# A change to a kernel

A Trainium2 kernel in raw Bass. Each change is traced through the code before it is run; then its result is given, and at the end why.

## The inputs

From the reference program:

~~~python
D_MODEL = 1024
BATCH = 1
SEQ = 256
DEPTH = 2
N_MEM = 256
RMS_EPS = 1e-6
MAX_POS_OFFSET = 1024
MASK_VALUE = -1e30
SSM_GROUPS = 32
SSM_GROUP_CH = 16
SSM_WIDTH = SSM_GROUPS * SSM_GROUP_CH
SSM_STATE = 64
MLA_HEADS = 8
MLA_Q_RANK = 512
MLA_KV_RANK = 256
MLA_NOPE = 64
MLA_ROPE = 32
MLA_V = 64
MLA_WIDTH = MLA_HEADS * MLA_V
ROPE_THETA = 10000.0
Q_BLOCK = 128
HG_HEADS = 4
HG_DK = 128
HG_DV = 128
HG_WIDTH = HG_HEADS * HG_DK
HG_CHUNK = 64
X_HEADS = 4
X_HEAD_DIM = 128
X_WIDTH = X_HEADS * X_HEAD_DIM
D_FF = -(-(8 * D_MODEL) // (3 * 256)) * 256
N_BRANCH = 3
IN_SPLITS = [SSM_WIDTH, MLA_Q_RANK, MLA_KV_RANK, MLA_ROPE,
             HG_HEADS * HG_DK, HG_HEADS * HG_DK, HG_HEADS * HG_DV, HG_HEADS * HG_DV,
             N_BRANCH * D_MODEL]
D_IN = sum(IN_SPLITS)
HEAD_DIM = 64
A_HEADS = 8
A_KV = 1
A_WINDOW = 128
A_QBLOCK = 128
B_HEADS = 8
B_KV = 2
CMP_LEN = 32
CMP_STRIDE = 16
CMP_HIDDEN = 256
SLC_LEN = 64
SLC_TOPN = 8
WIN_LEN = 512
B_QBLOCK = 128
C_HEADS = 16
def setup_inputs(seed=0):
    out = dict(first_inputs(seed))
    for name, value in second_inputs(seed + 1).items():
        if name != "x":
            out[name + "_2"] = value
    return out
def setup_inputs(seed=0):
    import zlib
    import numpy as np
    out = dict(_drawn_inputs(seed))
    spreads = {}
    factors = {'ssm_lam_re': 64.0,
     'ssm_lam_im': 3.712,
     'ssm_b_re': 5.275,
     'ssm_b_im': 5.169,
     'ssm_c_re': 5.256,
     'ssm_c_im': 5.194,
     'ssm_log_step': 3.943,
     'mla_q_norm': 8.0,
     'mla_kv_norm': 4.61,
     'norm_cross': 7.441,
     'norm_mem': 4.862,
     'b_ada_2': 8.0,
     'norm_g_2': 8.0,
     'a_sinks_2': 22.211,
     'cmp_pe_k_2': 8.0,
     'cmp_w1_k_2': 5.437,
     'cmp_w2_k_2': 5.116,
     'cmp_pe_v_2': 8.0,
     'final_g_2': 7.38}
    for name, (base, spread) in spreads.items():
        noise = np.random.default_rng([zlib.crc32(name.encode()), seed]).standard_normal(out[name].shape)
        drawn = base * np.exp(spread * noise) if base else spread * noise
        out[name] = __import__('jax').numpy.asarray(drawn.astype(out[name].dtype))
    for name, factor in factors.items():
        out[name] = (out[name] * factor).astype(out[name].dtype)
    return out
~~~

## The kernel

This version passes the check below. Parts that the changes do not touch are left out, as marked.

~~~python
from contextlib import ExitStack
import itertools
import math
import numpy as np
import concourse.bass as bass
from concourse import mybir
F32 = mybir.dt.float32
I32 = mybir.dt.int32
U8 = mybir.dt.uint8
ALU = mybir.AluOpType
ACT = mybir.ActivationFunctionType
AXX = mybir.AxisListType.X
P = 128
S = 256
TT = S // P
D = 1024
KT = D // P
DEPTH = 2
# ... lines 19 to 36 left out
QK = NOPE + ROPE
# ... lines 38 to 42 left out
HALF = 64
# ... lines 44 to 46 left out
CMP_N, CMP_L, CMP_S, CMP_H = 15, 32, 16, 256
# ... lines 48 to 79 left out
    at, cols, n = {}, [], 0
    for name, a in parts.items():
        at[name] = (n, n + a.shape[1])
# ... lines 83 to 97 left out
class Jobs:
    def __init__(self, names, work_done, work_free, bank, first=0):
        self.at = {n: first + i for i, n in enumerate(names)}
# ... lines 101 to 105 left out
    def begin(self, pe, name, early=False):
        n = self.at[name]
        if early:
            self.begun.add(n)
        else:
            while self.next in self.begun:
                self.next += 1
            assert n == self.next, (name, n, self.next)
            self.next += 1
        if n >= len(self.free):
            pe.wait_ge(self.free[n % len(self.free)], n // len(self.free))
        return self.bank(n % len(self.free))
    def full(self, eng, name):
        n = self.at[name]
        eng.wait_ge(self.done, n + 1)
        return self.bank(n % len(self.free))
    def evacuated(self, eng, name):
        n = self.at[name]
        eng.wait_ge(self.free[n % len(self.free)], n // len(self.free) + 1)
    def release(self, ins, name):
        ins.then_inc(self.free[self.at[name] % len(self.free)], 1)
class Ring:
    def __init__(self, pieces, landed, done, ring):
        self.pieces, self.landed, self.done, self.ring = pieces, landed, done, ring
        self.at = {p[0]: i for i, p in enumerate(pieces)}
        assert len(self.at) == len(pieces)
    def start(self, eng, n):
        _, src, kt, cols, _, _ = self.pieces[n]
        dst = self.ring[:, n % RING, 0:kt * cols].rearrange("p (k n) -> p k n", k=kt)
        if len(src) == 1:
            eng.dma_start(dst, src[0]).then_inc(self.landed[n % RING], 16)
        else:
            half = cols // 2
            eng.dma_start(dst[:, :, 0:half], src[0]).then_inc(self.landed[n % RING], 16)
            eng.dma_start(dst[:, :, half:cols], src[1]).then_inc(self.landed[n % RING], 16)
    def landed_first(self, eng):
        eng.wait_ge(self.landed[0], 16)
# ... lines 143 to 154 left out
    def arrived(self, eng, key):
        n = self.at[key]
        dmas = sum(p[5] for p in self.pieces[n % RING:n + 1:RING])
        eng.wait_ge(self.landed[n % RING], 16 * dmas)
        _, _, kt, cols, _, _ = self.pieces[n]
        return self.ring[:, n % RING, 0:kt * cols].rearrange("p (k n) -> p k n", k=kt)
class Weights:
    def __init__(self, ring, stage):
        self.ring, self.stage = ring, stage
    def arrived(self, eng, key):
        return self.ring.arrived(eng, f"{self.stage} {key}")
# ... lines 166 to 171 left out
class Chain:
    def __init__(self, eng, step):
        self.eng, (self.sem, self.count) = eng, step
    def __call__(self, ins):
        ins.then_inc(self.sem, 1)
        self.count[0] += 1
        self.eng.wait_ge(self.sem, self.count[0])
class Attention:
    def __init__(self, units, jobs, ojobs, sems, probs, turned, stats, ident, base=0):
        self.u, self.jobs, self.ojobs = units, jobs, ojobs
        self.negmax_ready, self.rows_ready = sems
        self.probs, self.turned, self.stats, self.ident = probs, turned, stats, ident
        self.steps = len(units) + LAG + 1
        self.base = base
# ... lines 186 to 192 stand in the diff
            u["wait"](pe)
            for t in range(TT):
# ... lines 195 to 200 stand in the diff
            b = self.jobs.begin(pe, f"{u['name']} turned")
            pe.wait_ge(self.rows_ready, self.base + j + 1)
            for t in range(TT):
                for s in range(-(-u["keys"][t] // P)):
                    n = min(P, u["keys"][t] - s * P)
                    ins = nc.tensor.transpose(b[0:n, s * S + t * P:s * S + (t + 1) * P],
                                              self.probs[:, j % PROBS, t, s * P:s * P + n], self.ident)
            ins.then_inc(self.jobs.done, 1)
        if 0 <= i - LAG - 1 < len(self.u):
            j = i - LAG - 1
            u = self.u[j]
            ojob, half, first, last = u["out"]
            if half == 0 and first:
                self.obank = self.ojobs.begin(pe, ojob)
            b = self.obank[:, half * S:half * S + S]
            self.jobs.evacuated(pe, f"{u['name']} turned")
            if "v_wait" in u:
                u["v_wait"](pe)
            vs = u["v"]
            for s, v in enumerate(vs):
                n = v.shape[0]
                t0 = P if s and u["keys"][0] <= P else 0
                ins = nc.tensor.matmul(b[:, t0:S], v, self.turned[0:n, j % 2, s, t0:S],
                                       start=first and s == 0, stop=last and s == len(vs) - 1)
            if half == u["halves"] - 1 and last:
                ins.then_inc(self.ojobs.done, 1)
# ... lines 227 to 286 left out
                    ins = nc.vector.tensor_scalar(row, row, inv[:, t:t + 1], u["gate"][:, t:t + 1], ALU.mult, ALU.mult)
# ... lines 288 to 298 left out
    def __init__(self, units, jobs, ojobs, sems, psum, scratch, stats, ident, base=0):
        self.u, self.jobs, self.ojobs, self.psum = units, jobs, ojobs, psum
# ... lines 301 to 308 left out
        at = 768 * (i % (PAIR_LAG + 1)) + (128 * h if t == 0 else 256 + 256 * h)
        return self.probs[:, at:at + n]
    def column(self, i, s):
        at = 768 * (i % 2) + 512 * s
# ... lines 313 to 320 left out
    def pe(self, nc, pe, i):
        if 0 <= i - PAIR_LAG - 1 < len(self.u):
            self.outputs(nc, pe, i - PAIR_LAG - 1)
        if i < len(self.u):
            self.scores(nc, pe, (i,))
        if 0 <= i - PAIR_LAG < len(self.u):
            self.turn(nc, pe, i - PAIR_LAG)
    def outputs(self, nc, pe, j):
        u = self.u[j]
        ojob, first, last = u["out"]
# ... lines 331 to 350 left out
        for at in range(last + 1):
# ... lines 352 to 451 left out
                    ins = nc.vector.tensor_scalar(row, row, inv[:, h, t:t + 1], u["gate"](h)[:, t:t + 1], ALU.mult,
                                                  ALU.mult)
# ... lines 454 to 458 left out
        ojob, first, last = u["out"]
# ... lines 460 to 465 left out
def pair_jobs(units, fill=None):
# ... lines 467 to 475 left out
def tensor_helpers(nc, pe, jobs, ojobs, ring, m):
    ones, ident = m["const"]("ones"), m["const"]("ident")
    def close(ins):
        ins.then_inc(jobs.done, 1)
# ... lines 480 to 486 left out
    def sum_squares_after(name, source, squares, before, summed, nth, outputs, between=None):
# ... lines 488 to 499 left out
    def transposed(name, pieces, c0, src, kt, widths=(P, P), ready=None, tile_ready=None,
                   wait_tile=None):
        b = jobs.begin(pe, name)
        w = [ring.arrived(pe, p) for p in pieces]
        tile = src if callable(src) else lambda k: src[:, k, :]
        if ready:
            pe.wait_ge(*ready)
        for n, width in enumerate(widths):
            for k in range(kt):
                if wait_tile and n == 0:
                    wait_tile(k)
                if tile_ready and n == 0:
                    pe.wait_ge(tile_ready[0], tile_ready[1] + k + 1)
                ins = nc.tensor.matmul(b[0:width, n * S:n * S + S],
                                       w[k // 4][:, k % 4, c0[n]:c0[n] + width], tile(k),
                                       start=k == 0, stop=k == kt - 1)
        close(ins)
    def natural(name, pieces, src, kt, tiles, c0=0, width=512):
        b = jobs.begin(pe, name)
        w = [ring.arrived(pe, p) for p in pieces]
        for n, t in enumerate(tiles):
            for k in range(kt):
                ins = nc.tensor.matmul(b[:, n * S:n * S + width], src[:, k, t * P:(t + 1) * P],
                                       w[k // 4][:, k % 4, c0:c0 + width], start=k == 0, stop=k == kt - 1)
        close(ins)
# ... lines 525 to 554 left out
    at = ROWS["b_ada"][0] + 4 * n
# ... lines 556 to 560 left out
    link(V.scalar_tensor_tensor(out=t, in0=r, scalar=-0.5 / n, in1=r, op0=ALU.mult, op1=ALU.mult))
    link(V.scalar_tensor_tensor(out=t, in0=total, scalar=n * EPS, in1=t, op0=ALU.add, op1=ALU.mult))
    return V.scalar_tensor_tensor(out=r, in0=t, scalar=1.5, in1=r, op0=ALU.add, op1=ALU.mult)
def add_squares(V, dve, link, squares, summed, pair, before):
# ... lines 565 to 569 left out
    dve.sem_inc(summed, 1)
# ... lines 571 to 573 left out
def attention_jobs(units, fill=None):
    names = []
# ... lines 576 to 584 stand in the diff
HG_VISITS = [(("ql0",), ("128", "0")), (("ql1", "kvl"), ("64", "32")), (("krope", "hi0"), ("16", "8")),
             (("hi1", "hg0"), ("4", "2")), (("hg1", "u0"), ("1",))]
GROUP = 4
GROUPS = NPAIR // GROUP
SSM_STEPS = ["bu 0", "u1", "hg out", "gate 0", "hg square", "gate 1", "gate 2", "bu 1", "out 0", "gate 3", "gate 4",
             "bu 2", "gate 5", "out 1", "gate 6", "bu 3", "gate 7", "out 2"]
# ... lines 591 to 597 stand in the diff
FIRST_PIECES = 2
FF_STEPS, DOWN_STEPS = 11, 4
PRODUCTS = {"a": (1, 2), "b": (6, 5), "c": (7, 4), "d": (3,)}
ORDER = (("a", 1), ("a", 2), ("b", 6), ("b", 5), ("c", 7), ("c", 4), ("d", 3))
FIRST_DOWN_ORDER = (("a", 1), ("b", 5), ("a", 2), ("b", 6), ("c", 7), ("c", 4), ("d", 3))
SUM_OF = {5: 0, 6: 1, 7: 2, 3: 3}
MIXED_OF = {5: 0, 6: 1, 7: 2, 4: 3}
# ... lines 605 to 611 stand in the diff
    n = 4 if g < 2 else 3
    return range(8 * g + n * half, 8 * g + n * half + n)
def layer_plan(layer, before):
# ... lines 615 to 620 left out
    for fill, levels in HG_VISITS:
# ... lines 622 to 634 left out
    for _, turned, scored, fill in MLA_VISITS:
        names += [f"{MLA_UNITS[i]} turned {s}" for i in turned for s in range(2)]
        names += [f"{MLA_UNITS[i]} scores {n}" for i in scored for n in range(2)] + fill
# ... lines 638 to 644 stand in the diff
        names += [f"{x}{u}" for x in "abcd"] + (["next params"] if u == FF_STEPS else [])
    return names
def layer_o_plan(layer):
    names = ["square latents", "hg out 0", "hg out 1", "ssm out 0", "ssm out 1"] + [f"mla heads{c}" for c in range(4)]
    names += ["square xc", "mem heads0", "mem heads1", "square xf"]
    return names + [f"ada{l}{n} turned" for l, n in ADA_GAP[layer]]
def layer_pieces(a, layer):
    out = []
    def piece(key, w, k0, kt, c0, cols, last, of=layer):
        source = [w[of, k0 * P:(k0 + kt) * P, c0:c0 + cols].rearrange("(k p) n -> p k n", p=P)]
        out.append((key, source, kt, cols, last, 1))
    def wide(key, w, c0, cols, last, of=layer):
        for h in range(2):
            piece(f"{key}.{h}", w, 4 * h, 4, c0, cols, last, of)
# ... lines 659 to 678 left out
    for n in range(2):
        piece(f"glu gate.{n}", a["ssm_w_glu"], 0, 4, 1024 + 512 * n, 512, f"glu gate{2 * n + 1}")
        piece(f"glu out.{n}", a["ssm_w_glu"], 0, 4, 512 * n, 512, f"glu out{2 * n + 1}")
        piece(f"hgrn out.{n}", a["hg_w_o"], 0, 4, 512 * n, 512, f"hgrn out{2 * n + 1}")
        piece(f"mla out.{n}", a["mla_w_o"], 0, 4, 512 * n, 512, f"mla out{2 * n + 1}")
# ... lines 684 to 691 stand in the diff
    def gate_up(c):
        for h in range(2):
# ... lines 694 to 705 left out
def load_rows(eng, layer, a, m, rows_in):
    rows = m["rows"]
    def row(name, src):
        at, n = ROWS[name]
        eng.dma_start(rows[at:at + n, :], src).then_inc(rows_in, 16)
# ... lines 711 to 725 left out
    eng.dma_start(m["steps_in"], a["ssm_log_step"][layer].rearrange("(j g) -> j g", g=2)).then_inc(rows_in, 16)
    eng.dma_start(m["flag"], a["c_flags"][layer].partition_broadcast(P)).then_inc(rows_in, 16)
def load_raw(eng, layer, a, m, raw_in):
    braw, craw = m["braw"], m["craw"]
    def param(dst, src):
        eng.dma_start(dst, src).then_inc(raw_in, 16)
# ... lines 732 to 735 left out
def first_block_layer(nc, block, layer, a, m, sems, books):
    shared = sems["shared"]
    o_done = shared["o_done"]
    dve_step, act_step, pool_step = (shared[n] for n in ("dve_step", "act_step", "pool_step"))
    negmax_ready, rows_ready = shared["negmax_ready"], shared["rows_ready"]
    halves_moved = shared["halves_moved"]
    sig, next_sig = sems["named"][layer], sems["named"][layer + 1]
    psum = m["psum"]
    jobs, ojobs, ring = books[layer]
    jobs_before = books[layer - 1][0] if layer else None
    const, ident, ones = m["const"], m["const"]("ident"), m["const"]("ones")
    xT, hT, memT, par, sm = m["xT"], m["hT"], m["memT"], m["par"][layer], m["small"]
    G, QKr, SCR = m["G"], m["QK"], m["SCR"]
# ... lines 749 to 768 left out
    memN = QKr[:, 0:2048].rearrange("p (k t) -> p k t", t=S)
# ... lines 770 to 791 left out
    hg, uT, ql, kv, krope, kx, vx, vm = (m[n] for n in ("hg", "uT", "ql", "kv", "krope", "kx", "vx", "vm"))
# ... lines 793 to 795 left out
        at, _ = ROWS[name]
# ... lines 797 to 815 left out
    gate_two, gate_three, gate_four, gate_one = (bT[:, i // 2].rearrange("p a b -> p (a b)")[:, S * (i % 2):S * (i % 2) + S]
# ... lines 817 to 819 left out
        key = f"gate{4 + u}" if u < GATE_UNITS else f"mix{u - GATE_UNITS}"
        w = [ring.arrived(eng, f"{key}.{h}").rearrange("p k (g m n) -> p k g m n", g=2, m=2) for h in range(2)]
        return [[w[half][:, :, :, m_, :] for half in range(2)] for m_ in range(2)]
    def gate_sums(eng, u):
        if u < GATE_UNITS:
            first = vx[:, :, :].rearrange("p t (k g n) -> p (t k) g n", g=2, n=P)
            second = cT[:, 0:2].rearrange("p c a b -> p (c a b)").rearrange("p (k g n) -> p k g n", g=2, n=P)
        else:
# ... lines 828 to 833 stand in the diff
        return ff_sums[i].rearrange("p k g n -> p (k g n)")[:, 512 * g:512 * g + 512].rearrange("p (k n) -> p k n", n=P)
    def ff_block(half, g, n):
        at = down_half(half, g)
# ... lines 837 to 846 left out
    for c in range(MLA_H // 2):
# ... lines 848 to 850 left out
        mla_units.append(dict(
# ... lines 852 to 857 left out
            v=[[vm[:, s, c * P + 64 * h:c * P + 64 * h + 64] for h in range(2)] for s in range(TT)],
# ... lines 859 to 866 stand in the diff
            name=X_UNITS[h], keys=(S, S), scale=1.0 / math.sqrt(128), halves=2,
            wait=lambda pe: None,
            q=lambda t, h=h: ql[:, h, t * P:(t + 1) * P], k=lambda n, h=h: kx[:, h, 0:n],
            masks=[], v=[vx[:, s, h * P:(h + 1) * P] for s in range(TT)], v_wait=values_copied,
# ... lines 871 to 875 left out
    mem = Attention(mem_units, jobs, ojobs, att_sems, probs, turned, m["stats"], ident,
                    base=layer * UNITS + len(mla_units))
    @block.tensor
    def _(pe):
        (close, sum_squares, sum_squares_after, transposed, natural, sum_summed, ada,
         ada_turned) = tensor_helpers(nc, pe, jobs, ojobs, ring, m)
        def pair(n):
            return (2 * P * (n % 2), 2 * P * (n % 2) + P)
# ... lines 884 to 897 left out
        def turned_in(name, src, which, times=1):
# ... lines 899 to 907 left out
        def keys(name, c0, widths=(P, P)):
            transposed(name, ["kx.0", "kx.1"], c0, mem_gained, KT, widths, ready=(sig["mem_normed"], 1))
        def forget(n):
            transposed(f"hf{n}", ["hf.0", "hf.1"], pair(n), hT, KT,
                       tile_ready=(sig["normed"], 0) if n == 0 else None)
# ... lines 913 to 941 left out
        for n, part in enumerate(("re", "im")):
# ... lines 943 to 947 left out
        for n, part in enumerate(("re", "im")):
# ... lines 949 to 961 left out
        fill = {"hi0": lambda: natural("hi0", ["hi.0", "hi.1"], hT, KT, (0,)),
                "hi1": lambda: natural("hi1", ["hi.0", "hi.1"], hT, KT, (1,)),
                "hg0": lambda: transposed("hg0", ["hg.0", "hg.1"], pair(0), hT, KT),
                "hg1": lambda: transposed("hg1", ["hg.0", "hg.1"], pair(1), hT, KT),
                "u0": lambda: transposed("u0", ["u.0", "u.1"], pair(0), hT, KT),
                "u1": lambda: transposed("u1", ["u.0", "u.1"], pair(1), hT, KT),
# ... lines 968 to 1049 left out
        def gate(n):
# ... lines 1051 to 1107 left out
        def gate_job(name):
            mix, job = name[0] == "M", name[-1]
            u = int(name[1]) + (GATE_UNITS if mix else 0)
            b = jobs.begin(pe, name)
# ... lines 1112 to 1122 stand in the diff
                            m_, half = WEIGHTS_OF[p]
                            weights = q[m_][half][:, k, g, :]
                        else:
                            weights = made[SUM_OF[p]][:, k, g, :]
                        if p in TOKENS_OF:
                            half, n = TOKENS_OF[p]
                            tokens = hT[:, 4 * half + k, n * P:(n + 1) * P]
                        else:
                            tokens = mixed_tokens[MIXED_OF[p]][:, k, :]
# ... lines 1132 to 1148 left out
        for c in range(4):
# ... lines 1150 to 1153 left out
            transposed(f"hgrn out{c}", [f"hgrn out.{n}"], pair(c),
                       hg.rearrange("p (h t) -> p h t", t=S), 4, ready=(sig["hg_gated"], 1))
            if c == 0:
# ... lines 1157 to 1187 stand in the diff
            ada(*ADA_GAP[layer][i])
        sum_squares_after("square xf", sq, sig["squares"], 8, sig["summed"], 3, [
            lambda c=c: transposed(f"mem out{c}", [f"mem out.{c // 2}"], pair(c), uT, 4,
                                   wait_tile=lambda k: ojobs.evacuated(pe, f"mem heads{k // 2}"))
            for c in range(4)], lambda: adaption(0))
        adaption(1)
        for part in ADA_GAP[layer]:
            ada_turned(*part)
        def ff_operands(u, p):
            w = [ring.arrived(pe, f"ff{u}.{h}") for h in range(2)]
            for g in range(2):
                for k in range(4):
                    if p in WEIGHTS_OF:
                        m_, half = WEIGHTS_OF[p]
                        left = w[half][:, k, 256 * g + P * m_:256 * g + P * m_ + P]
                    else:
                        left = ff_sums[SUM_OF[p]][:, k, g, :]
                    if p in TOKENS_OF:
                        half, n = TOKENS_OF[p]
                        right = hT[:, 4 * half + k, n * P:(n + 1) * P]
                    else:
                        right = mixed[MIXED_OF[p]][:, k, :]
                    yield g * P, left, right, k == 0, k == 3
        def down_operands(u, p):
            w = [ring.arrived(pe, f"down{u - FF_STEPS}.{g}") for g in range(3)]
            for g in range(3):
                for k in range(len(down_half(0, g))):
                    if p in WEIGHTS_OF:
                        m_, half = WEIGHTS_OF[p]
                        left = w[g][:, down_half(half, g)[k] % 8, P * m_:P * m_ + P]
                    else:
                        left = down_sum(SUM_OF[p], g)[:, k, :]
                    if p in TOKENS_OF:
                        half, n = TOKENS_OF[p]
                        right = ff_block(half, g, n)[:, k, :]
                    else:
                        right = down_mixed(MIXED_OF[p], g)[:, k, :]
                    yield 0, left, right, g == k == 0, (g, k) == (2, 2)
        for u in range(FF_STEPS + DOWN_STEPS):
            down = u >= FF_STEPS
            banks, left_of = {}, {job: len(made) for job, made in PRODUCTS.items()}
            for job, p in FIRST_DOWN_ORDER if u == FF_STEPS else ORDER:
                if job not in banks:
                    banks[job] = jobs.begin(pe, f"{job}{u}")
                i = PRODUCTS[job].index(p)
                if u == 0 and job == "a":
                    pe.wait_ge(sig["normed"], 2 * KT + 4 * (i + 1))
# ... lines 1235 to 1241 stand in the diff
                    at += S * i
                    ins = nc.tensor.matmul(banks[job][:, at:at + P], left, right, start=first, stop=last)
                left_of[job] -= 1
# ... lines 1245 to 1249 left out
    def _(act):
        link = Chain(act, act_step)
# ... lines 1252 to 1261 left out
        def copy(name, dst, width=2 * S, rows_=P, func=ACT.Copy, scale=1.0):
            b = jobs.full(act, name)[0:rows_, 0:width]
            if len(dst.shape) == 3:
                b = b.rearrange("p (n t) -> p n t", n=dst.shape[1])
            jobs.release(nc.scalar.activation(dst, b, func, scale=scale), name)
        if layer == 0:
# ... lines 1268 to 1270 left out
            for half in range(2):
                at = slice(half * D // 2, (half + 1) * D // 2)
                act.dma_start(mem_in[:, :, at], a["mem"][0, :, at].rearrange("(t p) n -> p t n", p=P)).then_inc(
# ... lines 1274 to 1396 left out
        for n in range(2):
            root(E[1][:, n * 512:(n + 1) * 512], f"hg square {n}", slice(0, 512), P).then_inc(sig["root"], 1)
# ... lines 1399 to 1419 left out
        nc.scalar.activation(uT, uT, ACT.Gelu_apprx_tanh).then_inc(sig["gelu_done"], 1)
        act.wait_ge(sig["states"], 8)
        for _, turned, scored, _ in MLA_VISITS:
            for i in turned:
                mla.copies(nc, act, i)
            for i in scored:
                mla.exponentials(nc, act, i)
                if i % 2 == 0:
# ... lines 1428 to 1431 left out
                    nc.scalar.activation(gate_one, b[:, 0:S], ACT.Copy).then_inc(sig["parts_copied"], 1)
        jobs.evacuated(act, "gate7")
        for n in range(3):
            if n == 2:
                act.wait_ge(sig["gates_made"], GATE_UNITS)
# ... lines 1437 to 1443 left out
        for u in range(MIX_UNITS):
            b = jobs.full(act, f"M{u} a")
            jobs.evacuated(act, f"M{u - 1} b" if u else f"G{GATE_UNITS - 1} b")
            nc.scalar.activation(gate_one, b[:, 0:S], ACT.Copy).then_inc(sig["parts_copied"], 1)
            if u == 0:
                link(approximate_root(nc, m["warm"], m["eps"], 1, m["eps"]))
            act.wait_ge(sig["mix_added"], u + 1)
# ... lines 1451 to 1467 stand in the diff
        ada_copy(*ADA_GAP[layer][0])
# ... lines 1469 to 1481 left out
        for u in range(FF_STEPS + DOWN_STEPS):
# ... lines 1483 to 1486 left out
            nc.scalar.activation(one[:, 0:width], b[:, 0:width], ACT.Copy).then_inc(sig["parts_copied"], 1)
# ... lines 1488 to 1494 left out
    def _(pool):
# ... lines 1496 to 1515 left out
        nc.gpsimd.memset(SCR[:, 2560:3072], 0.0).then_inc(sig["attn_cleared"], 1)
    @block.vector
    def _(dve):
        link = Chain(dve, dve_step)
        V = nc.vector
# ... lines 1521 to 1589 left out
        link(V.scalar_tensor_tensor(out=turns, in0=lim, scalar=1.0 / TWO_PI, in1=step, op0=ALU.mult, op1=ALU.mult))
        link(V.tensor_scalar(mod, turns, ROUND, ROUND, ALU.add, ALU.subtract))
        link(V.tensor_tensor(turns, turns, mod, ALU.subtract))
        V.scalar_tensor_tensor(out=absturns, in0=turns, scalar=-1.0, in1=turns, op0=ALU.mult,
                               op1=ALU.max).then_inc(sig["angle_ready"], 1)
# ... lines 1595 to 1829 left out
        def sum_gates(u, which):
            q, made = gate_quarters(dve, u), gate_sums(dve, u)
# ... lines 1832 to 1835 left out
                dve.sem_inc(sig["weights_mixed"], 1)
        def mix_gate_tokens(which, to=gate_mixed):
            t = [[hT[:, 4 * half:4 * half + 4, n * P:(n + 1) * P] for n in range(2)] for half in range(2)]
            operands = ((t[0][1], t[0][0]), (t[1][1], to[0]), (t[1][1], t[0][1]), (t[1][0], to[1]))
            for i in which:
                link(V.tensor_tensor(to[i], *operands[i], ALU.subtract))
                dve.sem_inc(sig["tokens_mixed"], 1)
        def gate_store(name):
            u, job = int(name[1]), name[-1]
            made = gates[:, 16 + 4 * u:20 + 4 * u, :].rearrange("p (g m) (n t) -> p g m n t", m=2, n=2)
            b = jobs.full(dve, name)
            first, second = b[:, 0:S], b[:, S:2 * S]
            def put(m_, n, x, y):
                return V.tensor_tensor(made[:, :, m_, n, :], x.rearrange("p (g t) -> p g t", g=2),
                                       y.rearrange("p (g t) -> p g t", g=2), ALU.add)
            if job == "a":
                dve.wait_ge(sig["parts_copied"], u + 1)
# ... lines 1853 to 1862 left out
            else:
# ... lines 1864 to 1866 left out
                dve.sem_inc(sig["gates_made"], 1)
# ... lines 1868 to 1877 left out
        dve.sem_inc(sig["rope_done"], 1)
        ssm_store(1)
        ojobs.evacuated(dve, "ssm out 1")
        dve.sem_inc(sig["y_ready"], 1)
# ... lines 1882 to 1896 left out
                gate_store(f"G{u} d")
# ... lines 1898 to 1903 stand in the diff
            g = [gates[:, 8 * n + 2 * c:8 * n + 2 * c + 2, :].rearrange("p n t -> p (n t)") for n in range(3)]
            mg = hT[:, 2 * c:2 * c + 2, :].rearrange("p n t -> p (n t)")
            jobs.evacuated(dve, f"glu gate{c}")
# ... lines 1907 to 1910 left out
            dve.sem_inc(sig["glu_mixed"], 1)
            V.tensor_tensor(mg, tmp[0], g[0], ALU.mult)
            for n, name in ((2, f"hgrn out{c}"), (1, f"mla out{c}")):
                b = jobs.full(dve, name)
                jobs.release(V.tensor_tensor(tmp[1], b, g[n], ALU.mult), name)
# ... lines 1916 to 1921 stand in the diff
                    add_squares(V, dve, link, sig["squares"], sig["summed"], lambda c: sq[:, 2 * c:2 * c + 2, :], before)
# ... lines 1923 to 1927 left out
        for u in range(MIX_UNITS):
            x = xT[:, 4 * u:4 * u + 4, :].rearrange("p (g m) (n t) -> p g m n t", m=2, n=2)
            def add_mix(m_, n, what):
                to = x[:, :, m_, n, :]
                return V.tensor_tensor(to, to, what.rearrange("p (g t) -> p g t", g=2), ALU.add)
            dve.wait_ge(sig["parts_copied"], GATE_UNITS + u + 1)
# ... lines 1934 to 1939 stand in the diff
            sum_gates(GATE_UNITS + u, (3,))
            jobs.evacuated(dve, f"M{u} b")
            add_mix(0, 1, gate_four)
# ... lines 1943 to 1948 left out
            if u:
                dve.wait_ge(sig["squares"], 6)
                link(V.tensor_tensor(sq[:, 0:2, :], sq[:, 0:2, :], sq[:, 2:4, :], ALU.add))
                dve.sem_inc(sig["summed"], 1)
            b = jobs.full(dve, f"M{u} d")
            jobs.release(add_mix(0, 1, b[:, 0:S]), f"M{u} d")
            for job in "acd":
                jobs.evacuated(dve, f"M{u} {job}")
# ... lines 1957 to 1966 stand in the diff
            for i in which:
                x, y, op = ((q[1][0], q[1][1], ALU.add), (ff_sums[0], q[0][0], ALU.subtract),
                            (q[0][0], q[1][0], ALU.subtract), (q[0][1], ff_sums[1], ALU.subtract))[i]
                link(V.tensor_tensor(ff_sums[i], x, y, op))
                dve.sem_inc(sig["weights_mixed"], 1)
        def mix_down(u, which):
# ... lines 1973 to 1977 left out
            for i in which:
# ... lines 1979 to 1989 left out
                dve.sem_inc(sig["weights_mixed"], 1)
        def mix_tokens():
            t = [[hT[:, 4 * half:4 * half + 4, n * P:(n + 1) * P] for n in range(2)] for half in range(2)]
            dve.wait_ge(sig["normed"], 3 * KT)
            for i, (x, y) in enumerate(((t[0][1], t[0][0]), (t[1][1], mixed[0]), (t[1][1], t[0][1]),
                                        (t[1][0], mixed[1]))):
                link(V.tensor_tensor(mixed[i], x, y, ALU.subtract))
                dve.sem_inc(sig["tokens_mixed"], 1)
        def mix_down_tokens(g, which):
            t = [[ff_block(half, g, n) for n in range(2)] for half in range(2)]
            operands = ((t[0][1], t[0][0]), (t[1][1], down_mixed(0, g)), (t[1][1], t[0][1]),
                        (t[1][0], down_mixed(1, g)))
            for i in which:
                link(V.tensor_tensor(down_mixed(i, g), *operands[i], ALU.subtract))
                if g == 2:
                    dve.sem_inc(sig["tokens_mixed"], 1)
# ... lines 2006 to 2012 left out
        for u in range(FF_STEPS):
            dve.wait_ge(sig["parts_copied"], UNITS_AHEAD + u + 1)
# ... lines 2015 to 2132 left out
    def piece(key, w, k0, kt, c0, cols, last, of=0):
        source = [w[of, k0 * P:(k0 + kt) * P, c0:c0 + cols].rearrange("(k p) n -> p k n", p=P)]
        out.append((key, source, kt, cols, last, 1))
    def wide(key, w, c0, cols, last, of=0):
        for h in range(2):
            piece(f"{key}.{h}", w, 4 * h, 4, c0, cols, last, of)
    def ada(layer, n):
        wide(f"ada{layer}{n}", a["w_ada_2"], 512 * n, 512, f"ada{layer}{n}", layer)
    for part in ADA_FIRST:
# ... lines 2142 to 2180 left out
        at, n = ROWS2[name]
# ... lines 2182 to 2189 left out
def second_block(nc, block, a, m, sems, books, out):
    shared = sems["shared"]
    dve_step, act_step = shared["dve_step"], shared["act_step"]
    negmax_ready, rows_ready = shared["negmax_ready"], shared["rows_ready"]
    halves_moved = shared["halves_moved"]
    sig = sems["named"][DEPTH]
    psum = m["psum"]
    jobs, ojobs, ring = books[DEPTH]
    const, ident, ones = m["const"], m["const"]("ident"), m["const"]("ones")
    xT, hT, par, rstd, rows, ada = m["xT"], m["hT"], m["par2"], m["rstd"], m["rows2"], m["ada"]
    G, QKr, SCR = m["G"], m["QK"], m["SCR"]
# ... lines 2201 to 2220 left out
    U = [G[:, 3648 + 512 * i:4160 + 512 * i].rearrange("p (m n) -> p m n", m=16) for i in range(2)]
# ... lines 2222 to 2234 left out
        at, _ = ROWS2[name]
# ... lines 2236 to 2252 left out
        half = (slice(0, 64), slice(64, P))
# ... lines 2254 to 2309 left out
        def pair(n):
            return (2 * P * (n % 2), 2 * P * (n % 2) + P)
        def wide(key):
            return [f"{key}.0", f"{key}.1"]
# ... lines 2314 to 2318 left out
        for part in ADA_FIRST[0:2]:
# ... lines 2320 to 2322 left out
                       tile_ready=(sig["normed"], 0) if n == 0 else None)
# ... lines 2324 to 2421 left out
        def last_output(prefix, name, before, nth, between=None):
# ... lines 2423 to 2468 left out
                       tile_ready=(sig["normed"], KT) if name == "q0" else None)
# ... lines 2470 to 2486 left out
        for c, c0 in zip((3, 4), pair(3)):
# ... lines 2488 to 2503 left out
        link = Chain(act, act_step)
        def copy(name, dst, c0=0, width=2 * S, rows_=P, func=ACT.Copy, last=True, scale=1.0):
            b = jobs.full(act, name)[0:rows_, c0:c0 + width]
            if len(dst.shape) == 3:
                b = b.rearrange("p (n t) -> p n t", n=dst.shape[1])
            ins = nc.scalar.activation(dst, b, func, scale=scale)
            if last:
                jobs.release(ins, name)
        def turned_pairs(job, of, n=0, tiles=2, rows_=P, scale=1.0):
# ... lines 2513 to 2653 left out
        link = Chain(dve, dve_step)
        V = nc.vector
# ... lines 2656 to 2677 left out
        def residual(prefix, layer, before, all_tiles, after=None):
# ... lines 2679 to 2741 left out
        for half in range(2):
# ... lines 2743 to 2747 left out
        for part in ADA_FIRST:
# ... lines 2749 to 2789 left out
                dve.sem_inc(sig["weights_mixed"], 1)
# ... lines 2791 to 2796 left out
                dve.sem_inc(sig["tokens_mixed"], 1)
# ... lines 2798 to 2871 left out
    first, second = sems["named"][0], sems["named"][DEPTH]
# ... lines 2873 to 2875 left out
        def put(dst, src, signal):
            sp.dma_start(dst, src).then_inc(signal, 16)
# ... lines 2878 to 2920 left out
        m["ring"] = sb("ring", [P, RING, 2048])
        for name in ("xT", "hT", "memT"):
            m[name] = sb(name, [P, KT, S])[:, :, :]
        m["G"] = sb("G", [P, 6176])
        m["QK"] = sb("QK", [P, 4096])
        m["SCR"] = sb("SCR", [P, 5120])
# ... lines 2927 to 2947 left out
        m["hg"] = sb("hg", [P, 1024])[:, :]
        for name in ("uT", "ql", "kx"):
            m[name] = sb(name, [P, 4, S])[:, :, :]
        m["kv"] = sb("kv", [P, 2, S])[:, :, :]
# ... lines 2952 to 3026 left out
~~~

## The check

Each version is built for the chip and then run in the instruction-level simulator with its race detector on. The run must end, and the outputs must be finite and agree with the reference within bounds. A version can fail by a data race, a semaphore race, a deadlock, NaN or inf, wrong values, a read of memory that it has not written, or a refusal by the build. The simulator fills memory that was never written with NaN and refuses most reads of bytes that still belong to an earlier tile.

## Change 1, to the kernel above

~~~diff
--- before.py
+++ after.py
@@ -186,7 +186,7 @@
     def stat(self, i, kind):
         c = 8 * (i % 4) + 2 * kind
         return self.stats[:, c:c + 2]
-    def pe(self, nc, pe, i):
+    def pe(self, nc, pe, i, between):
         if i < len(self.u):
             u = self.u[i]
             b = self.jobs.begin(pe, f"{u['name']} scores")
@@ -195,6 +195,7 @@
                 n = u["keys"][t]
                 ins = nc.tensor.matmul(b[:, t * S:t * S + n], u["q"](t), u["k"](n), start=True, stop=True)
             ins.then_inc(self.jobs.done, 1)
+        between()
         if 0 <= i - LAG < len(self.u):
             j = i - LAG
             u = self.u[j]
@@ -576,9 +577,9 @@
     for i in range(len(units) + LAG + 1):
         if i < len(units):
             names.append(f"{units[i]} scores")
+        names += (fill or {}).get(i, [])
         if 0 <= i - LAG < len(units):
             names.append(f"{units[i - LAG]} turned")
-        names += [x for x in (fill or {}).get(i, []) if not x.startswith(("silu", "part"))]
     return names
 HG_STEPS = ["128"] + [str(m) for m in LEVELS]
 HG_FILL = {0: ["ql0"], 1: ["ql1"], 2: ["kvl"], 3: ["krope", "hi0"], 4: ["hi1"], 5: ["hg0"], 6: ["hg1"], 7: ["u0"]}
@@ -591,7 +592,9 @@
 MLA_UNITS = [f"mla{c}" for c in range(MLA_H // 2)]
 MLA_VISITS = [((), (), (0, 1), ["G0 a", "G0 b", "G0 c", "G0 d"]), ((), (0, 1), (2, 3), ["G1 a", "G1 b", "G1 c", "G1 d"]),
               ((0, 1), (2, 3), (), ["glu gate0", "glu out0"]), ((2, 3), (), (), [])]
-X_FILL = {3: ["vx1 right"]}
+X_FILL = {3: ["vx d"]}
+CROSS = ["vx", "xq"]
+CROSS_FIRST = ["vx a", "vx b", "xq a", "xq b", "xq c", "xq d", "vx c"]
 X_UNITS = [f"mem{h}" for h in range(X_H)]
 UNITS = len(MLA_UNITS) + len(X_UNITS)
 NROWS_IN, NRAW_IN = 16, 4
@@ -605,7 +608,14 @@
 WEIGHTS_OF = {1: (0, 0), 2: (0, 1), 4: (1, 1)}
 TOKENS_OF = {1: (0, 0), 2: (1, 0), 3: (1, 1)}
 GATE_UNITS, MIX_UNITS = 2, 2
-UNITS_AHEAD = GATE_UNITS + MIX_UNITS
+UNITS_BEFORE_CROSS = GATE_UNITS + MIX_UNITS
+UNITS_AHEAD = UNITS_BEFORE_CROSS + len(CROSS)
+TOKEN_SETS = ["gate", "vx", "mix", "xq", "ff", "down"]
+WEIGHT_SUMS = [(key, i) for key in ("G0", "G1") for i in range(4)]
+WEIGHT_SUMS += [("M0", 0), ("M0", 1), ("M0", 2), ("vx", 0), ("M0", 3), ("M1", 0), ("M1", 1), ("M1", 2), ("vx", 1), ("M1", 3)]
+WEIGHT_SUMS += [("xq", 0), ("xq", 1), ("vx", 2), ("xq", 2), ("xq", 3), ("vx", 3)]
+def sums_made(key, i):
+    return WEIGHT_SUMS.index((key, i)) + 1
 ADA_SLOTS = 5
 ADA_GAP = [[(0, 0), (0, 1)], [(0, 2), (0, 3)]]
 def down_half(half, g):
@@ -638,7 +648,7 @@
     for c in range(4):
         names += ([f"glu gate{c}", f"glu out{c}"] if c else []) + [f"hgrn out{c}", f"mla out{c}"]
     names += [f"M{u} {x}" for u in range(MIX_UNITS) for x in "abcd"]
-    names += ["vx0 left", "vx0 right", "xq0", "xq1", "vx1 left"] + attention_jobs(X_UNITS, X_FILL)
+    names += CROSS_FIRST + attention_jobs(X_UNITS, X_FILL)
     names += [f"mem out{c}" for c in range(4)]
     names += [f"ada{l}{n}" for l, n in ADA_GAP[layer]]
     for u in range(FF_STEPS + DOWN_STEPS):
@@ -684,8 +694,9 @@
     for n in range(MIX_UNITS):
         for h in range(2):
             piece(f"mix{n}.{h}", a["w_out"], 4 * h, 4, 512 * n, 512, f"M{n} {'cd'[h]}")
-    wide("vx", a["x_w_kv"], 512, 512, "vx1 right")
-    wide("xq", a["x_w_q"], 0, 512, "xq1")
+    for key, w, c0 in (("vx", a["x_w_kv"], 512), ("xq", a["x_w_q"], 0)):
+        for h in range(2):
+            piece(f"{key}.{h}", w, 4 * h, 4, c0, 512, f"{key} {'cd'[h]}")
     for n in range(2):
         piece(f"mem out.{n}", a["x_w_o"], 0, 4, 512 * n, 512, f"mem out{2 * n + 1}")
     gu = a["ffn_w_gate_up"]
@@ -828,6 +839,21 @@
             first, second = (SCR[:, 2560 + 1024 * i:3584 + 1024 * i].rearrange("p (k g n) -> p k g n", g=2, n=P)
                              for i in range(2))
         return [first, second, gate_quarters(eng, u)[1][0], first]
+    cross_tokens = {"vx": lambda half, n: memN[:, 4 * half:4 * half + 4, n * P:(n + 1) * P],
+                    "xq": lambda half, n: hT[:, 4 * half:4 * half + 4, n * P:(n + 1) * P]}
+    cross_mixed = {"vx": [vm[:, 0, :], vm[:, 1, :], kv.rearrange("p k t -> p (k t)"), SCR[:, 2048:2560]],
+                   "xq": [G[:, 512 * i:512 * i + 512] for i in range(4)]}
+    cross_mixed = {key: [x.rearrange("p (k n) -> p k n", n=P) for x in cross_mixed[key]] for key in CROSS}
+    cross_parts = {"vx": [gate_one, gate_two, gate_one, gate_four],
+                   "xq": [G[:, 2048 + S * i:2304 + S * i] for i in (0, 1, 0, 2)]}
+    def cross_quarters(eng, key):
+        split = "p k (m g n) -> p k g m n" if key == "vx" else "p k (g m n) -> p k g m n"
+        w = [ring.arrived(eng, f"{key}.{h}").rearrange(split, g=2, m=2) for h in range(2)]
+        return [[w[half][:, :, :, m_, :] for half in range(2)] for m_ in range(2)]
+    def cross_sums(eng, key):
+        first, second = (hg, uT.rearrange("p k t -> p (k t)")) if key == "vx" else (G[:, 4096:5120], G[:, 5120:6144])
+        first, second = (x.rearrange("p (k g n) -> p k g n", g=2, n=P) for x in (first, second))
+        return [first, second, cross_quarters(eng, key)[1][0], first]
     def down_sum(i, g):
         if g == 2:
             return tails[i].rearrange("p (k n) -> p k n", n=P)
@@ -859,8 +885,8 @@
             out=(f"mla heads{c}", True, True),
             store=lambda nc_, b, c=c: nc_.vector.tensor_copy(oT[:, c, :], b[:, 0:S])))
     def values_copied(pe):
-        for name in ("vx0 left", "vx0 right", "vx1 left", "vx1 right"):
-            jobs.evacuated(pe, name)
+        for job in "abcd":
+            jobs.evacuated(pe, f"vx {job}")
     mem_units = []
     for h in range(X_H):
         mem_units.append(dict(
@@ -1112,11 +1138,11 @@
             q, made, mixed_tokens = gate_quarters(pe, u), gate_sums(pe, u), mix_mixed if mix else gate_mixed
             for i, p in enumerate(PRODUCTS[job]):
                 if p in MIXED_OF:
-                    pe.wait_ge(sig["tokens_mixed"], 4 * mix + MIXED_OF[p] + 1)
+                    pe.wait_ge(sig["tokens_mixed"], 4 * TOKEN_SETS.index("mix" if mix else "gate") + MIXED_OF[p] + 1)
                 elif mix:
                     pe.wait_ge(sig["merged"], 2 * TOKENS_OF[p][0] + 2)
                 if p in SUM_OF:
-                    pe.wait_ge(sig["weights_mixed"], 4 * u + SUM_OF[p] + 1)
+                    pe.wait_ge(sig["weights_mixed"], sums_made(name[0:2], SUM_OF[p]))
                 for g in range(2):
                     for k in range(4):
                         if p in WEIGHTS_OF:
@@ -1157,31 +1183,54 @@
                 ojobs.evacuated(pe, "mla heads3")
                 ojobs.evacuated(pe, "mla heads2")
             transposed(f"mla out{c}", [f"mla out.{n}"], pair(c), oT, 4)
-        def half_vx(name):
-            pe.wait_ge(sig["mem_normed"], 2)
-            natural(name, ["vx.0", "vx.1"], memN, KT, (int(name[2]),), 256 if name.endswith("right") else 0, 256)
+        def cross_job(name):
+            key, job = name.split()
+            b = jobs.begin(pe, name)
+            q, made = cross_quarters(pe, key), cross_sums(pe, key)
+            for i, p in enumerate(PRODUCTS[job]):
+                if p in MIXED_OF:
+                    pe.wait_ge(sig["tokens_mixed"], 4 * TOKEN_SETS.index(key) + MIXED_OF[p] + 1)
+                    tokens = cross_mixed[key][MIXED_OF[p]]
+                else:
+                    if key == "vx":
+                        pe.wait_ge(sig["mem_normed"], 2)
+                    else:
+                        pe.wait_ge(sig["normed"], KT + 4 * TOKENS_OF[p][0] + 4)
+                    tokens = cross_tokens[key](*TOKENS_OF[p])
+                if p in SUM_OF:
+                    pe.wait_ge(sig["weights_mixed"], sums_made(key, SUM_OF[p]))
+                    weights = made[SUM_OF[p]]
+                else:
+                    m_, half = WEIGHTS_OF[p]
+                    weights = q[m_][half]
+                for g in range(1 if key == "vx" else 2):
+                    for k in range(4):
+                        if key == "vx":
+                            ins = nc.tensor.matmul(b[:, S * i:S * i + S], tokens[:, k, :],
+                                                   weights[:, k].rearrange("p g n -> p (g n)"),
+                                                   start=k == 0, stop=k == 3)
+                        else:
+                            at = S * i + P * g
+                            ins = nc.tensor.matmul(b[:, at:at + P], weights[:, k, g, :], tokens[:, k, :],
+                                                   start=k == 0, stop=k == 3)
+            close(ins)
         for u in range(MIX_UNITS):
             for job in "abcd":
                 gate_job(f"M{u} {job}")
         b = ojobs.begin(pe, "square xc")
-        half_vx("vx0 left")
+        cross_job("vx a")
         pe.wait_ge(sig["summed"], 2)
         for k in (0, 1, 4, 5, 6, 7):
             if k in (4, 6):
                 pe.wait_ge(sig["squares"], 4 + k // 2 + 1)
             ins = nc.tensor.matmul(b[:, 0:S], ones, sq[:, k, :], start=k == 0, stop=k == 7)
         ins.then_inc(o_done, 1)
-        half_vx("vx0 right")
-        for n in range(2):
-            transposed(f"xq{n}", ["xq.0", "xq.1"], pair(n), hT, KT,
-                       tile_ready=(sig["normed"], KT) if n == 0 else None)
-        half_vx("vx1 left")
-        jobs.evacuated(pe, "xq0")
-        jobs.evacuated(pe, "xq1")
+        for name in CROSS_FIRST[1:]:
+            cross_job(name)
+        for job in "abcd":
+            jobs.evacuated(pe, f"xq {job}")
         for i in range(mem.steps):
-            mem.pe(nc, pe, i)
-            for name in X_FILL.get(i, []):
-                half_vx(name)
+            mem.pe(nc, pe, i, lambda: [cross_job(name) for name in X_FILL.get(i, [])])
         def adaption(i):
             if layer == i == 0:
                 pe.wait_ge(sig["c_spread"], 1)
@@ -1235,7 +1284,7 @@
                 if u == FF_STEPS and job == "a":
                     pe.wait_ge(sig["ff_ready"], FF_STEPS - 1 + i)
                 if p in MIXED_OF:
-                    pe.wait_ge(sig["tokens_mixed"], 4 * (2 + down) + MIXED_OF[p] + 1)
+                    pe.wait_ge(sig["tokens_mixed"], 4 * TOKEN_SETS.index("down" if down else "ff") + MIXED_OF[p] + 1)
                 if p in SUM_OF:
                     pe.wait_ge(sig["weights_mixed"], 4 * (UNITS_AHEAD + u) + SUM_OF[p] + 1)
                 for at, left, right, first, last in (down_operands if down else ff_operands)(u, p):
@@ -1451,17 +1500,15 @@
             for c in (2 * u, 2 * u + 1):
                 nc.scalar.activation(sq[:, 2 * c:2 * c + 2, :], xT[:, 2 * c:2 * c + 2, :],
                                      ACT.Square).then_inc(sig["squares"], 1)
-        copy("vx0 left", vx[:, 0, 0:256], 256)
+        b = jobs.full(act, "vx a")
+        jobs.evacuated(act, f"M{MIX_UNITS - 1} b")
+        nc.scalar.activation(cross_parts["vx"][0], b[:, 0:S], ACT.Copy).then_inc(sig["parts_copied"], 1)
         root(rstd[:, 0:S], "square xc", slice(0, S), D, ojobs).then_inc(sig["root"], 1)
-        copy("vx0 right", vx[:, 0, 256:512], 256)
-        for n in range(2):
-            copy(f"xq{n}", ql[:, 2 * n:2 * n + 2, :])
         link(nc.scalar.activation(m["warm"], m["eps"], ACT.Exp))
-        copy("vx1 left", vx[:, 1, 0:256], 256)
+        b = jobs.full(act, "xq a")
+        nc.scalar.activation(cross_parts["xq"][0], b[:, 0:S], ACT.Copy).then_inc(sig["parts_copied"], 1)
         for i in range(mem.steps):
             mem.act(nc, act, i)
-            if i == 3:
-                copy("vx1 right", vx[:, 1, 256:512], 256)
         def ada_copy(l, n):
             copy(f"ada{l}{n}", m["ada_rows"][(6 * l + n) % ADA_SLOTS])
         squares("mem out")
@@ -1898,6 +1945,43 @@
         for i in range(len(mla_units)):
             mla.stored(nc, dve, i)
         norm_memory(lambda k: memN[:, k, :], layer, sig["mem_normed"])
+        def mix_cross_tokens(key, which):
+            t = [[cross_tokens[key](half, n) for n in range(2)] for half in range(2)]
+            to = cross_mixed[key]
+            operands = ((t[0][1], t[0][0]), (t[1][1], to[0]), (t[1][1], t[0][1]), (t[1][0], to[1]))
+            for i in which:
+                link(V.tensor_tensor(to[i], *operands[i], ALU.subtract))
+                dve.sem_inc(sig["tokens_mixed"], 1)
+        def mix_cross_weights(key, i):
+            q, made = cross_quarters(dve, key), cross_sums(dve, key)
+            x, y, op = ((q[1][0], q[1][1], ALU.add), (made[0], q[0][0], ALU.subtract),
+                        (q[0][0], q[1][0], ALU.subtract), (q[0][1], made[1], ALU.subtract))[i]
+            link(V.tensor_tensor(made[i], x, y, op))
+            dve.sem_inc(sig["weights_mixed"], 1)
+        def cross_store(name):
+            key, job = name.split()
+            one_, two_, three_, four_ = cross_parts[key]
+            def put(m_, n, x, y):
+                if key == "vx":
+                    return V.tensor_tensor(vx[:, n, S * m_:S * m_ + S], x, y, ALU.add)
+                return V.tensor_tensor(ql.rearrange("p (g m) (n t) -> p g m n t", m=2, n=2)[:, :, m_, n, :],
+                                       x.rearrange("p (g t) -> p g t", g=2), y.rearrange("p (g t) -> p g t", g=2),
+                                       ALU.add)
+            b = jobs.full(dve, name)
+            first, second = b[:, 0:S], b[:, S:2 * S]
+            if job == "a":
+                dve.wait_ge(sig["parts_copied"], UNITS_BEFORE_CROSS + CROSS.index(key) + 1)
+                jobs.release(put(0, 0, one_, second), name)
+            elif job == "b":
+                link(V.tensor_tensor(two_, one_, first, ALU.add))
+                jobs.release(V.tensor_tensor(four_, two_, second, ALU.add), name)
+                jobs.evacuated(dve, name)
+            elif job == "c":
+                put(1, 1, four_, first)
+                link(V.tensor_tensor(three_, two_, first, ALU.add))
+                jobs.release(put(1, 0, three_, second), name)
+            else:
+                jobs.release(put(0, 1, four_, first), name)
         for c in range(4):
             if c == 3:
                 sum_gates(GATE_UNITS, (0, 1, 2))
@@ -1916,6 +2000,8 @@
                 jobs.evacuated(dve, name)
                 link(V.tensor_tensor(mg, mg, tmp[1], ALU.add))
             dve.sem_inc(sig["merged"], 1)
+            if c == 0:
+                mix_cross_tokens("vx", range(4))
         def residual(prefix, before=None):
             for c in range(4):
                 if c == 3 and before is not None:
@@ -1934,6 +2020,7 @@
             b = jobs.full(dve, f"M{u} a")
             link(add_mix(0, 0, gate_one))
             jobs.release(add_mix(0, 0, b[:, S:2 * S]), f"M{u} a")
+            mix_cross_weights("vx", u)
             b = jobs.full(dve, f"M{u} b")
             link(V.tensor_tensor(gate_two, gate_one, b[:, 0:S], ALU.add))
             jobs.release(V.tensor_tensor(gate_four, gate_two, b[:, S:2 * S], ALU.add), f"M{u} b")
@@ -1957,10 +2044,29 @@
             dve.sem_inc(sig["mix_added"], 1)
             if u + 1 < MIX_UNITS:
                 sum_gates(GATE_UNITS + u + 1, (0, 1, 2))
+        mix_cross_weights("xq", 0)
+        mix_cross_weights("xq", 1)
+        cross_store("vx a")
+        mix_cross_weights("vx", 2)
         refine("square xc", 5, [(slice(0, S), rstd[:, 0:S], D)], ojobs)
         norm("cross", xT, hT, KT, sig["normed"])
+        dve.wait_ge(sig["normed"], 2 * KT)
+        mix_cross_tokens("xq", (0, 1))
+        cross_store("xq a")
+        mix_cross_tokens("xq", (2,))
+        mix_cross_weights("xq", 2)
+        mix_cross_tokens("xq", (3,))
+        cross_store("xq b")
+        mix_cross_weights("xq", 3)
+        cross_store("xq c")
+        cross_store("vx b")
+        cross_store("xq d")
+        mix_cross_weights("vx", 3)
+        cross_store("vx c")
         for i in range(mem.steps):
             mem.dve(nc, dve, link, i)
+            if i == 2:
+                cross_store("vx d")
         def mix_ff(u, which):
             w = [ring.arrived(dve, f"ff{u}.{h}").rearrange("p k (g m n) -> p k g m n", g=2, m=2) for h in range(2)]
             q = [[w[half][:, :, :, m_, :] for half in range(2)] for m_ in range(2)]
~~~

### Trace

1. Hunks in order.
 - `Attention.pe` gains `between`, called after scores and before the transposes.
 - `attention_jobs` places fill names between "scores" and "turned".
 - New lists: `CROSS`, `CROSS_FIRST`, `WEIGHT_SUMS`, `TOKEN_SETS`. `UNITS_AHEAD` becomes 4+2=6.
 - Job names become vx a, vx b, xq a–d, vx c, with vx d at step 3.
 - Ring pieces vx.h and xq.h end at jobs c and d.
 - New views lie on memN, hT, vm, kv, SCR[2048:2560], G, hg, uT and the gate parts.
 - The tensor queue gets `cross_job`, the scalar queue two part copies, and the vector queue sums, mixes and stores. Counts in `tokens_mixed` and `weights_mixed` go by the lists.

2. Algebra. With A=q[m][half] and B=tokens[half][n], the sums are S1=A10+A11, S2=S1-A00, S3=A00-A10, S4=A01-S2. The mixes are T1=B01-B00, T2=B11-T1, T3=B11-B01, T4=B10-T2. `cross_store` gives C00=M1+M2, four=M1+M6+M5, C11=four+M7, C10=M1+M6+M7+M4, C01=four+M3. T4 carries the sign that makes +M4 right. All four blocks agree with the seven-product scheme.

3. Layout. For vx the split `(m g n)` makes m a contiguous 256-column half, and `put` writes `vx[:, n, S*m_:...]`. The matmul is tokens [128,128] against 256 columns, so the output is token by column. For xq the split `(g m n)` makes block 2g+m, as `ql`'s `(g m)` has it; `at = S*i + P*g` agrees with `(g t)`. Each bank holds at most 512 fp32. Groups run one after another, so a later `start` clears no group that is still accumulating.

4. Do the `weights_mixed` counts follow the list? Vector order: M0 0,1,2 in c==3; in u=0, vx 0 after M0 a, then M0 3; then M1 0,1,2; in u=1, vx 1, then M1 3; then xq 0, xq 1, vx 2, xq 2, xq 3, vx 3. The list reads the same. The total is 8+10+6=24=4*6, where the ff wait `4 * (UNITS_AHEAD + u)` begins. The G part rests on call lines that are partly left out.

5. `tokens_mixed`: vx is mixed at the end of c==0. The mix set needs merged half 0 (c=0 and 1), so it must come later; xq follows the cross norm; ff and down come after. `TOKEN_SETS` gives that order. `parts_copied`: vx is number 5 and xq number 6, and ff begins at 7.

6. Is any sum overwritten too soon? `made[3]` is `first`, which holds S1. S1 is read by product 5 in job b. `mix_cross_weights("xq", 3)` stands after `cross_store("xq b")`, and the vx one after `cross_store("vx b")`; each store begins with `jobs.full`. S3 overwrites A10 in the ring, whose only reader is S1, computed earlier on the same engine and followed by `link`. Products 1, 2 and 4 read A00, A01 and A11. No early overwrite.

7. Buffers borrowed. hg is last read by hgrn out3, and uT by the glu and hgrn phase; the vector engine writes them after `jobs.full(dve, "M0 a")`, which PE issues later. PE completes matmuls in program order per the Trainium skill's TensorE page. vm is free once `mla.stored` has run for every unit. The mem outputs reuse uT only after vx b and vx 3, both earlier in the vector queue. `gates` is consumed by the merge loop before G takes xq data. The owners of SCR[2048:2560] and bT are not printed; nothing printed contradicts the choice.

8. Does the memory mix read memN too early on its own engine? The Trainium skill's VectorE page warns that a same-engine read after a write needs a semaphore. `norm_memory` is followed by c==0, which has `link(V.tensor_tensor(mg, mg, tmp[1], ALU.add))` twice. That chain wait is on an instruction behind the norm in a strict FIFO. For hT there is the explicit `dve.wait_ge(sig["normed"], 2 * KT)`.

9. Scalar queue. gate_one is rewritten for vx a after `jobs.evacuated(act, "M1 b")`; that release is on `gate_four`, issued after gate_one's last read. Each a bank is read by ACT on [0:S], then by the vector engine only after `parts_copied`, so the two engines do not meet in one bank. In job b, four is followed by `jobs.evacuated(dve, name)`, the wait that its readers need.

10. Bank order. Number vx a 0, vx b 1, xq a–d 2–5, vx c 6, scores 7–10, vx d 11. vx b is released only after xq c (4). With N banks, xq c waits on job 4-N, which is job 1 only for N=3. The feed-forward order opens a, b and c and then d before the c and d stores, and four job banks or more look likely; N itself is not printed. With N=4, xq d waits on vx b, whose store needs only xq c. No cycle there.

11. Ring. The vector engine now needs vx.1 between M0 a and M0 b. Piece order puts mix0.0 five before vx.1 and mla out.1 six before. With RING of 6 or more the slot is freed by mla out3, already past; with 5 it would hang on M0 c. RING is not printed, so this stays a risk. xq.1 is needed after M1 d, when every mix piece is finished. The `last` jobs c and d cover the final reads: S3 and A11 in c, S4's source before d.

12. Attention. The old fill came at the end of step 3, while outputs(0) at step LAG+1 waits on all vx copies; the passing version therefore needed LAG of at least 3. Now vx d is issued between scores 3 and turned(3-LAG), before outputs(0). The name list puts "vx d" between the same two jobs, so the `begin` assertion holds. The vector engine waits for it after step 2. PE needs only free banks to reach it: scores 3 (10) at N=4 waits on vx c, and vx d (11) on scores 0, released through vector step 0. gate_four, hg and memN must outlive steps 0–2; memN already had to last through step 3. Whether probs or turned alias bT or hg is not shown.

13. The removed waits on xq0 and xq1 are replaced by evacuations of xq a–d before the scores, and `values_copied` waits on all four vx jobs. The removed `tile_ready` becomes `KT + 4*half + 4`, so 12 and 16 for KT=8.

14. Could another caller of `Attention.pe` lack `between`? Only `mem` is seen; the pair class has its own `pe`. Callers in omitted lines cannot be judged.

15. Weighing: counts, algebra and lifetimes close. The riskiest new access is the S4 write over S1, closed by `jobs.full` in `cross_store("vx b")`. What remains is ring depth and hidden aliases, first met as a hang or a race. The forecast is a pass.

Verdict before the run: it passes the check (chance of passing: 75 in 100).

### Result

The version passed the check. It also gave the right result on a Trainium2 chip.

## Why change 1 passed

A near version failed with a data race:

~~~text
RaceCondition: Single-core race (core 0)
READ(SCR) without proper synchronization with prior op WRITE(SCR) which is DVE instruction #371, but this READ is only synchronized with DVE instructions through #368.
Prior Instruction I-5095 : DVE TensorTensor wait:S[weights_landed0]>=96 out=[dt.float32@SCR_set+2560:[[5120, 128], [1, 1024]]] in=[dt.float32@ring_set:[[16384, 128], [256, 8], [1, 128]], dt.float32@SCR_set+3584:[[5120, 128], [1, 1024]]] op=AluOpType.subtract  update:S[dve_step]++1
[cut]
~~~

From that version to this one:

~~~diff
--- before.py
+++ after.py
@@ -596,5 +596,4 @@
 CROSS = ["vx", "xq"]
 CROSS_FIRST = ["vx a", "vx b", "xq a", "xq b", "xq c", "xq d", "vx c"]
-CROSS_SUMS = [("vx", 0), ("vx", 1), ("xq", 0), ("xq", 1), ("vx", 2), ("xq", 2), ("xq", 3), ("vx", 3)]
 X_UNITS = [f"mem{h}" for h in range(X_H)]
 UNITS = len(MLA_UNITS) + len(X_UNITS)
@@ -613,4 +612,9 @@
 UNITS_AHEAD = UNITS_BEFORE_CROSS + len(CROSS)
 TOKEN_SETS = ["gate", "vx", "mix", "xq", "ff", "down"]
+WEIGHT_SUMS = [(key, i) for key in ("G0", "G1") for i in range(4)]
+WEIGHT_SUMS += [("M0", 0), ("M0", 1), ("M0", 2), ("vx", 0), ("M0", 3), ("M1", 0), ("M1", 1), ("M1", 2), ("vx", 1), ("M1", 3)]
+WEIGHT_SUMS += [("xq", 0), ("xq", 1), ("vx", 2), ("xq", 2), ("xq", 3), ("vx", 3)]
+def sums_made(key, i):
+    return WEIGHT_SUMS.index((key, i)) + 1
 ADA_SLOTS = 5
 ADA_GAP = [[(0, 0), (0, 1)], [(0, 2), (0, 3)]]
@@ -1139,5 +1143,5 @@
                     pe.wait_ge(sig["merged"], 2 * TOKENS_OF[p][0] + 2)
                 if p in SUM_OF:
-                    pe.wait_ge(sig["weights_mixed"], 4 * u + SUM_OF[p] + 1)
+                    pe.wait_ge(sig["weights_mixed"], sums_made(name[0:2], SUM_OF[p]))
                 for g in range(2):
                     for k in range(4):
@@ -1195,5 +1199,5 @@
                     tokens = cross_tokens[key](*TOKENS_OF[p])
                 if p in SUM_OF:
-                    pe.wait_ge(sig["weights_mixed"], 4 * UNITS_BEFORE_CROSS + CROSS_SUMS.index((key, SUM_OF[p])) + 1)
+                    pe.wait_ge(sig["weights_mixed"], sums_made(key, SUM_OF[p]))
                     weights = made[SUM_OF[p]]
                 else:
~~~

The easiest place to break was the shared `weights_mixed` count. `mix_cross_weights("vx", u)` now increments it in the middle of each M unit. The vector order is eight G sums, M0 0–2 at 9–11, vx 0 at 12, then M0 3 at 13. M1 0–2 are 14–16, vx 1 is 17 and M1 3 is 18.

The near version kept `4 * u + SUM_OF[p] + 1`. For M0 product 3, u is 2 and the wait is 12, which vx 0 meets before M0 3 is written. The message fits: the prior write is a subtract into `SCR_set+2560` with `SCR_set+3584` as second input, that is, the fourth sum, `q[0][1]` minus `made[1]`, in `first`. The reader is not named. Likely it is the `M0 d` matmul: #368 as vx 0, then `gate_two`, `gate_four` and the fourth sum at #371. Every M1 wait was short too: 13, 14 and 15 for M1 0–2 against 14, 15 and 16, and 16 for M1 3 against 18 (not run separately).

The passing `sums_made(name[0:2], SUM_OF[p])` takes the position from the issue order and gives 13. The near cross wait for vx 0 was 17 against 12, which is late rather than unsafe.

The deciding rule comes from code and message: a wait on a shared count must name no earlier position than that of its own increment.

The trace in hindsight. The forecast was right. Step 4 decided it: it recounted the interleaved order against `WEIGHT_SUMS`, and its total of 24 holds.

Step 6 is false in "whose only reader is S1": S3 is `q[0][0]` minus `q[1][0]` written into `q[1][0]`, so A10 has two readers, S1 and S3 itself.

Step 11's "with 5 it would hang on M0 c" does not follow from printed lines, since PE may reach M0 c without the vx sum. Steps 7, 10, 11 and 12 left SCR and bT ownership, bank count, ring depth and the aliases of probs and turned to left-out lines; the passing run settles these doubts for the simulator, and the chip run gave the right result. Step 15 called another access riskiest, though step 4 had already closed the count.

To carry over. When new increments of a shared semaphore are interleaved with old ones, recount every existing wait on it, not just the new waits, against the issue order of the incrementing engine.
